# A change to a kernel

A Trainium2 kernel in Tile for eight cores. Each change is traced through the code before it is run; then its result is given, and at the end why.

## The inputs

From the reference program:

~~~python
D_MODEL = 1024
BATCH = 1
SEQ = 1024
DEPTH = 2
GRID_W = 64
CTX_LEN = 256
EPS = 1e-6
Q_BLOCK = 128
ROPE_THETA = 10000.0
F32 = jnp.float32
POOL_WINDOWS = (2, 4, 8, 16)
POOL_GROUP = D_MODEL // 8
POOL_WIDTH = POOL_GROUP * len(POOL_WINDOWS)
DIFF_HEADS = 4
DIFF_HEAD_DIM = 64
DIFF_V_DIM = 2 * DIFF_HEAD_DIM
DIFF_QK_WIDTH = DIFF_HEADS * 2 * DIFF_HEAD_DIM
DIFF_WIDTH = DIFF_HEADS * DIFF_V_DIM
AB_IN_WIDTH = POOL_WIDTH + 2 * DIFF_QK_WIDTH + DIFF_WIDTH
AB_OUT_WIDTH = POOL_WIDTH + DIFF_WIDTH
MLA_HEADS = 16
MLA_NOPE = 64
MLA_ROPE = 32
MLA_QK = MLA_NOPE + MLA_ROPE
MLA_V = 64
MLA_Q_RANK = 384
MLA_KV_RANK = 256
FFN_HIDDEN = -(-(8 * D_MODEL) // (3 * 256)) * 256
N_AB = (DEPTH + 1) // 2
N_MLA = DEPTH // 2
kernel_name = "hybrid_pool_diffattn_mla_prefix_dit"
~~~

The reference program's inputs, by name, type and shape, before any split over the cores:

~~~text
x: bfloat16 [1, 1024, 1024]
c: bfloat16 [1, 1024]
ctx: bfloat16 [1, 256, 1024]
c_ctx: bfloat16 [1024]
mod_w: bfloat16 [2, 1024, 6144]
mod_b: bfloat16 [2, 6144]
norm_mix_g: bfloat16 [2, 1024]
norm_ffn_g: bfloat16 [2, 1024]
ffn_w_gate: bfloat16 [2, 1024, 2816]
ffn_w_up: bfloat16 [2, 1024, 2816]
ffn_w_down: bfloat16 [2, 2816, 1024]
ab_w_in: bfloat16 [1, 1024, 2048]
ab_w_out: bfloat16 [1, 1024, 1024]
pool_w: bfloat16 [1, 4, 128, 128]
pool_scale: bfloat16 [1, 512]
diff_q_norm_g: bfloat16 [1, 64]
diff_k_norm_g: bfloat16 [1, 64]
diff_lam_q1: bfloat16 [1, 64]
diff_lam_k1: bfloat16 [1, 64]
diff_lam_q2: bfloat16 [1, 64]
diff_lam_k2: bfloat16 [1, 64]
diff_subln_g: bfloat16 [1, 128]
mla_w_dq: bfloat16 [1, 1024, 384]
mla_q_lat_g: bfloat16 [1, 384]
mla_w_uq: bfloat16 [1, 384, 1536]
mla_w_dkv: bfloat16 [1, 1024, 288]
mla_kv_lat_g: bfloat16 [1, 256]
mla_w_ukv: bfloat16 [1, 256, 2048]
mla_q_norm_g: bfloat16 [1, 96]
mla_k_norm_g: bfloat16 [1, 96]
mla_w_out: bfloat16 [1, 1024, 1024]
~~~

## The kernel

This version passes the check below. Parts that the changes do not touch are left out, as marked.

~~~python
import numpy as np
import concourse.bass as bass
from concourse import mybir
F32 = mybir.dt.float32
BF = mybir.dt.bfloat16
F16 = mybir.dt.float16
FR = mybir.dt.float32r
AF = mybir.ActivationFunctionType
OP = mybir.AluOpType
AX = mybir.AxisListType
ET = mybir.EngineType
DEBUG = False
DBGN = []
P = 128
EPS = 1e-6
GROUPS = [list(range(8))]
KB = 1024
def input_shard_spec():
    return {}
def _rope_tables(n_freq):
    f = (10000.0 ** (-np.arange(n_freq, dtype=np.float32) / np.float32(n_freq))).astype(np.float32)
    t = np.arange(1024)
    ang = np.concatenate([(t // 64).astype(np.float32)[:, None] * f, (t % 64).astype(np.float32)[:, None] * f], -1)
    n = 2 * n_freq
    out = np.zeros((P, 2, 10, n), np.float32)
    out[:, 0, :2] = 1.0
    out[:, 0, 2:] = np.cos(ang).reshape(8, P, n).transpose(1, 0, 2)
    out[:, 1, 2:] = np.sin(ang).reshape(8, P, n).transpose(1, 0, 2)
    return out
# ... lines 30 to 33 left out
        def full(n):
            m = np.zeros((n, n), np.float32)
            for t in range(n):
                lo, hi = max(t - w // 2, 0), min(t - w // 2 + w, n)
                m[lo:hi, t] = 1.0 / (hi - lo)
                m[t, t] -= 1.0
            return m
# ... lines 41 to 47 left out
_SZ = {F32: 4, FR: 4, BF: 2, F16: 2}
class Arena:
    def __init__(self, pool, lo, hi):
        self.pool, self.lo, self.hi, self.cur = pool, lo, hi, lo
    def t(self, shape, dt, name, bufs=1):
        n = _SZ[dt]
        for s in shape[1:]:
            n *= s
        n = (n + 31) // 32 * 32
        assert self.cur + n * bufs <= self.hi, (name, self.cur, n * bufs, self.hi)
        off = self.cur
        self.cur += n * bufs
        if bufs == 1:
            return self.pool.tile(shape, dt, name=name, tag=name, offset=off, bufs=1)
        return [self.pool.tile(shape, dt, name=f"{name}_{i}", tag=f"{name}_{i}", offset=off + i * n, bufs=1) for i in range(bufs)]
def kernel(tc, ins, outs):
    nc = tc.nc
    V, A, G, T, SY = nc.vector, nc.scalar, nc.gpsimd, nc.tensor, nc.sync
    out = outs[0]
    def dbg(name, ap):
        if DEBUG:
            d = nc.dram_tensor("dbg_" + name, list(ap.shape), ap.dtype if ap.dtype != FR else F32, kind="Internal")
            G.dma_start(out=d[tuple(slice(None) for _ in ap.shape)], in_=ap if ap.dtype != FR else ap.bitcast(F32))
            DBGN.append("dbg_" + name)
    def bc(ap, axis, n):
        u = ap.unsqueeze(axis)
        s = list(u.shape)
        s[axis] = n
        return u.to_broadcast(s)
    def allgather(pairs):
        with tc.collective(replica_groups=GROUPS, shared_outs=[d for d, _ in pairs], sems=1) as cc:
            (rv,) = cc.sems
            for d, s in pairs:
                cc.remote_dma_broadcast_einops(d, s, remote_sem=rv, repeat="R p f -> S p R f")
            cc.wait_inc(rv, 16 * len(pairs), acquire=[d for d, _ in pairs])
    def alltoall(dst, src):
        with tc.collective(replica_groups=GROUPS, shared_outs=[dst], sems=1) as cc:
            (rv,) = cc.sems
            cc.remote_dma_broadcast_einops(dst, src, remote_sem=rv, rearrange="R p S f -> S p R f")
            cc.wait_inc(rv, 16, acquire=[dst])
    def rsqrt(dst, src, scale, tmp):
        A.activation(tmp, src, AF.Ln, bias=epsc[0:src.shape[0], :], scale=scale)
        A.activation(dst, tmp, AF.Exp, scale=-0.5)
    def dep(a, b, sync=True):
        tc.add_manual_dep(a.ins, b.ins.name, mybir.DependencyInfo(
            mybir.DependencyClass.Sync if sync else mybir.DependencyClass.NoSync, mybir.DependencyReason.DATA), reason="order")
# ... lines 94 to 99 left out
    with ExitStack() as es:
        pp = es.enter_context(tc.sbuf_pool(name="pp", bufs=1))
        big = es.enter_context(tc.sbuf_pool(name="big", bufs=1))
        psp = es.enter_context(tc.psum_pool(name="psp", bufs=1))
        def bank(i, shape, dt, name):
            return psp.tile(shape, dt, name=name, tag=f"b{i}", bufs=1)
        NRING, NG = 8, 11
        RING0, WD0, LW0, C0, TOP = 0, 64 * KB, 108 * KB, 137 * KB, 196 * KB
        A.preload_act_table_set("natural_log_exp_and_others")
        ident32 = pp.tile([P, P], F32, name="ident32")
        identb = pp.tile([P, P], BF, name="identb")
        ident16 = pp.tile([P, P], F16, name="ident16")
        onesr = pp.tile([P, P], FR, name="onesr")
        epsc = pp.tile([P, 1], F32, name="epsc")
        rowsA = pp.tile([48, P], BF, name="rowsA")
        rowsB = pp.tile([96, P], BF, name="rowsB")
        SY.dma_start(out=rowsA[0:8, :], in_=ins["c"][0].rearrange("(k p) -> k p", p=P))
        A.dma_start(out=ident32[:], in_=eye_d[:, :])
        A.dma_start(out=rowsA[8:16, :], in_=ins["c_ctx"].rearrange("(k p) -> k p", p=P))
        A.dma_start(out=rowsA[16:32, :], in_=ins["norm_mix_g"].rearrange("l (k p) -> (l k) p", p=P))
        A.dma_start(out=rowsA[32:48, :], in_=ins["norm_ffn_g"].rearrange("l (k p) -> (l k) p", p=P))
        A.dma_start(out=rowsB[:, :], in_=ins["mod_b"].rearrange("l (k p) -> (l k) p", p=P))
# ... lines 122 to 125 left out
        vecA = pp.tile([P, 48], F32, name="vecA")
        vecB = pp.tile([P, 96], F32, name="vecB")
        mv = pp.tile([P, 8, 4], F16, name="mv")
        modl = [pp.tile([P, 48, 2], F32, name=f"mod{l}") for l in range(2)]
        G1 = [pp.tile([P, 8, 2], F32, name=f"G1_{l}") for l in range(2)]
        G2 = [pp.tile([P, 8, 2], F32, name=f"G2_{l}") for l in range(2)]
        neglam = pp.tile([P, 1], F32, name="neglam")
        sublng = pp.tile([P, 1], F32, name="sublng")
        hT = pp.tile([P, 8, 160], F32, name="hT")
        sh1 = pp.tile([P, 8, 2], F16, name="sh1")
        shF = [pp.tile([P, 8, 2], F16, name=f"shF{l}") for l in range(2)]
        brow = pp.tile([2, 672], F16, name="brow")
        brT = [pp.tile([2, 2, 512], F16, name="brT")]
        cbt = [pp.tile([P, 4, 2], F16, name=f"cbt{i}") for i in range(2)]
        msk = pp.tile([2, 160], F32, name="msk")
        lg = pp.tile([5, P], BF, name="lg")
        def wslice(w, lo, n):
            return w[:, bass.ds(lo, n)].rearrange("(k p) f -> p k f", p=P)
# ... lines 144 to 201 left out
        PQ = l0.t([P, 10, 320], F32, "PQ")
        qkn = l0.t([P, 10, 2, 65], F32, "qkn")
        UD = l0.t([P, 10, 2, 64], F16, "UD")
        VA = l0.t([P, 10, 129], F16, "VA")
        QT = l0.t([P, 1280], FR, "QT")
        KT = l0.t([P, 1280], FR, "KT")
# ... lines 208 to 217 left out
        def gated(d):
            if gate[0] is not None:
                dep(d, gate[0])
            if chain[0] is not None:
                dep(d, chain[0], False)
            if chain_on[0]:
                chain[0] = d
            return d
        def warm(n, bk, nm, after=None):
            pj = bank(bk, [P, 4, 128], F32, "warm" + nm)
            for i in range(n):
                w_ = T.matmul(pj[:], ident16[:], bc(ident16[:], 1, 4), start=True, stop=True)
                if after is not None and i == 0:
                    dep(w_, after)
        def mod_mms(pm, wm, parts):
            for hf in range(2):
                for q in range(8 * parts):
                    k, hl = q // parts, q % parts
                    T.matmul(pm[:, hf * 2:hf * 2 + 2], wm[:, k, hf * 128:(hf + 1) * 128], mv[:, k, hl * 2:hl * 2 + 2],
                             start=(q == 0), stop=(q == 8 * parts - 1))
        def rope_tab(i, hf):
            sl = slice(hf * 32, hf * 32 + 32)
            so = slice(32 - hf * 32, 64 - hf * 32)
            V.tensor_tensor(tC[:, :, i, sl], rope0[:, 0], bc(growf[:, i, sl], 1, 10), OP.mult)
            G.tensor_tensor(tS[:, :, i, sl], rope0[:, 1], bc((ngrow if hf == 0 else growf)[:, i, so], 1, 10), OP.mult)
        pj_ = {}
        def proj_mm(t, bk, ks):
            if t not in pj_:
                pj_[t] = bank(bk, [P, 512], F32, f"pj{t}")
            for k in ks:
                st_ = aCc[:, k, t * 128:(t + 1) * 128] if t < 2 else aL[k // 4][:, t - 2, k % 4, :]
                T.matmul(pj_[t][:, 0:320], st_, wall[:, k, :], start=(k == 0), stop=(k == 7))
        def proj_ev(t, eng=None):
            if eng is V:
                return V.tensor_copy(PQ[:, t], pj_[t][:, 0:320])
            return A.activation(PQ[:, t], pj_[t][:, 0:320], AF.Copy)
        def rope_a(g, n):
            s = slice(2 * g, 2 * g + 2)
            sq, t1, t2 = sq_[n % 2], t1_[n % 2], t2_[n % 2]
            A.activation(sq[:], PQ[:, s, 0:128], AF.Square)
            src_ = PQ[:, s, 0:128].rearrange("p t (b d) -> p t b d", b=2)
            G.tensor_tensor(t2[:, :, :, 0:32], src_[:, :, :, 32:64], tS[:, s, :, 0:32], OP.mult)
            G.tensor_tensor(t2[:, :, :, 32:64], src_[:, :, :, 0:32], tS[:, s, :, 32:64], OP.mult)
            V.tensor_tensor(t1[:], PQ[:, s, 0:128], tC[:, s].rearrange("p t b d -> p t (b d)"), OP.mult)
            return V.reduce_sum(ssq[:, s], sq[:].rearrange("p t (b d) -> p t b d", b=2), axis=AX.X)
        def rope_b(g, n):
            s = slice(2 * g, 2 * g + 2)
            t1, t2 = t1_[n % 2], t2_[n % 2]
            rsqrt(ssq[:, s], ssq[:, s], 1.0 / 64, lnq[:, s])
            V.tensor_tensor(t1[:], t1[:], t2[:].rearrange("p t b d -> p t (b d)"), OP.add)
            V.tensor_tensor(qkn[:, s, :, 0:64], t1[:].rearrange("p t (b d) -> p t b d", b=2), bc(ssq[:, s], 3, 64), OP.mult)
        def uv(g):
            s = slice(2 * g, 2 * g + 2)
            G.tensor_copy(VA[:, s, 0:128], PQ[:, s, 192:320])
            G.tensor_copy(UD[:, s], bc(PQ[:, s, 128:192], 2, 2))
        def tr_pair(g, n):
            pt = bank(6 + n % 2, [P, 2, 2, 128], F32, f"ptq{g}")
            for b in range(2):
                for i in range(2):
                    T.transpose(out=pt[0:65, b, i, :], in_=qkn[:, 2 * g + i, b, :], identity=ident32[:])
            A.activation(KT[0:65, g * 256:(g + 1) * 256], pt[0:65, 1].rearrange("p a b -> p (a b)"), AF.Copy)
            if n % 2:
                V.tensor_copy(QT[0:65, g * 256:(g + 1) * 256], pt[0:65, 0].rearrange("p a b -> p (a b)"))
            else:
                A.activation(QT[0:65, g * 256:(g + 1) * 256], pt[0:65, 0].rearrange("p a b -> p (a b)"), AF.Copy)
# ... lines 283 to 396 left out
        PT_ = wdA.t([P, 10, 256], F16, "PT", bufs=2)
# ... lines 398 to 411 left out
        def load_gu(l, c, part=None):
            if part == 1:
                gated(SY.dma_start(out=wu_t[l, c][:], in_=ins["ffn_w_up"][l, :, c * 256:(c + 1) * 256].rearrange("(k p) f -> p k f", p=P)))
                return
            o = RING0 + (c % NRING) * 8 * KB
            g_ = big.tile([P, 8, 256], BF, name=f"wg{l}_{c}", tag=f"wg{l}_{c}", offset=o, bufs=1)
            u_ = big.tile([P, 8, 256], BF, name=f"wu{l}_{c}", tag=f"wu{l}_{c}", offset=o + 4 * KB, bufs=1)
            gated(SY.dma_start(out=g_[:], in_=ins["ffn_w_gate"][l, :, c * 256:(c + 1) * 256].rearrange("(k p) f -> p k f", p=P)))
            if part is None:
                gated(SY.dma_start(out=u_[:], in_=ins["ffn_w_up"][l, :, c * 256:(c + 1) * 256].rearrange("(k p) f -> p k f", p=P)))
            wg_t[l, c], wu_t[l, c] = g_, u_
# ... lines 423 to 430 left out
        def l1_latent_loads():
            gated(SY.dma_start(out=wdkv[:], in_=ins["mla_w_dkv"][0].rearrange("(k p) f -> p k f", p=P)))
            gated(SY.dma_start(out=wdq[:], in_=ins["mla_w_dq"][0].rearrange("(k p) f -> p k f", p=P)))
            gated(SY.dma_start(out=wukv[:], in_=wslice(ins["mla_w_ukv"][0], pid * 256, 256)))
            gated(SY.dma_start(out=wuq[:], in_=wslice(ins["mla_w_uq"][0], pid * 192, 192)))
            gated(SY.dma_start(out=lg[0:2, :], in_=ins["mla_kv_lat_g"][0].rearrange("(k p) -> k p", p=P)))
            gated(SY.dma_start(out=lg[2:5, :], in_=ins["mla_q_lat_g"][0].rearrange("(k p) -> k p", p=P)))
# ... lines 438 to 453 left out
        def mod_blocks(bs):
            if bs[0] == 0:
                anch["pm"] = bank(5, [P, 5, 4], F32, "pmx")
            pm = anch["pm"]
            for b in bs:
                mod_mms(pm[:, b], wmx[:, b], 1)
            if bs[-1] == 4:
                anch["pool"] = V.tensor_copy(msx[:].rearrange("p (b f) -> p b f", b=5), pm[:])
# ... lines 462 to 488 left out
        def nk(u):
            return 2 if u == 0 else 10
        def max_pieces(n, after=None):
# ... lines 492 to 498 left out
                    def f(qi=qi, t=t, c=c, nch=nch):
                        w = min(512, w_all - c * 512)
                        sn = bank(sncnt[0] % 3, [P, 512], F32, f"sn{sncnt[0]}")
                        sncnt[0] += 1
                        T.matmul(sn[:, 0:w], QT[:, t * 128:(t + 1) * 128], KT[:, c * 512:c * 512 + w], start=True, stop=True)
                        mxt = mx_[(2 * n + qi) % 3]
                        r_ = V.reduce_max(mxt[:, c:c + 1], sn[:, 0:w], axis=AX.X)
                        if after is not None:
                            dep(r_, after)
                        if c == nch - 1:
                            V.reduce_max(mn_[n % 3][:, qi, 64:65], mxt[:, 0:nch], axis=AX.X, negate=True)
                    out_.append(f)
            return out_
        def max_tr(n):
            u = units[n]
            pm = bank(6, [P, 2, 128], F32, f"pmn{n}")
            for qi in range(2):
                T.transpose(out=pm[0:65, qi, :], in_=mn_[n % 3][:, qi, :], identity=ident32[:])
            A.activation(QT[64:65, u * 256:(u + 1) * 256], pm[64:65].rearrange("p a b -> p (a b)"), AF.Copy)
        def st_group(n, g):
            u = units[n]
            st = bank(3 + stcnt[0] % 2, [P, 2, 256], F32, f"st{stcnt[0]}")
            stcnt[0] += 1
            for j in range(2):
                i = 2 * g + j
                T.matmul(st[:, j, :], KT[:, i * 128:(i + 1) * 128], QT[:, u * 256:(u + 1) * 256], start=True, stop=True)
            return A.activation(PT_[n % 2][:, 2 * g:2 * g + 2, :], st[:], AF.Exp)
# ... lines 526 to 531 left out
                    def f(qi=qi, i=i):
                        T.matmul(po[:, qi, 0:129], PT_[n % 2][:, i, qi * 128:(qi + 1) * 128], VA[:, i, :], start=(i == 0), stop=(i == nk(u) - 1))
                    out_.append(f)
            def fin():
                V.reciprocal(rc_[n % 2][:].unsqueeze(2), po[:, :, 128:129])
                V.tensor_tensor(on_[n % 2][:], po[:, :, 0:128], bc(rc_[n % 2][:], 2, 128), OP.mult)
            def tr():
                pt = bank(6, [P, 2, 128], F16, f"pto{n}")
                for qi in range(2):
                    T.transpose(out=pt[:, qi, :], in_=on_[n % 2][:, qi, :], identity=ident16[:])
                if u == 0:
                    A.activation(osend[:, :, 128:160], pt[:].rearrange("p t (s f) -> p (t s) f", s=4), AF.Copy)
                else:
                    A.activation(osend[:, 2 * u - 2:2 * u, 0:128], pt[:], AF.Copy)
            return out_, fin, tr
        pw_ = {}
        def wo_mm(ms, ks):
            for m in ms:
                if m // 3 not in pw_:
                    pw_[m // 3] = bank((7, 5, 6)[m // 3], [P, 3, 160], F32, f"pwo{m // 3}")
            for k in ks:
                for m in ms:
                    w_ = T.matmul(pw_[m // 3][:, m % 3, :], wo[:, k, m * 128:(m + 1) * 128], mix[:, k, :], start=(k == 0 and m % 3 == 0),
                                  stop=(k == 7), skip_group_check=True)
            return w_
        cbn = [0]
        def row_bias(nm, bks, nv, col, parts, dst, off):
# ... lines 559 to 562 left out
            def mm(i):
                if i == 0:
                    t[0] = bank(bks[0], [P, 4, 2], F32, "c" + nm)
                w_, j, wd_ = tl[i]
                for k in range(8):
                    T.matmul(t[0][0:wd_, i, 0:nv], w_[:, k, j:j + wd_], col[:, k, 0:nv], start=(k == 0), stop=(k == 7))
                if i == n - 1:
                    full = n if wd_ == 128 else n - 1
                    V.tensor_copy(cb_[:, 0:full, 0:nv], t[0][:, 0:full, 0:nv])
                    if full < n:
                        V.tensor_copy(cb_[0:wd_, full, 0:nv], t[0][0:wd_, full, 0:nv])
            def row():
                pr = bank(bks[1], [2, 512], F32, nm)
                for i, (_, _, wd_) in enumerate(tl):
                    T.matmul(pr[0:nv, i * 128:i * 128 + wd_], cb_[0:wd_, i, 0:nv], ident16[0:wd_, 0:wd_], start=True, stop=True)
                m = (n - 1) * 128 + tl[-1][2]
                V.tensor_copy(dst[:, off:off + m], pr[0:nv, 0:m])
            return [lambda i=i: mm(i) for i in range(n)] + [row]
        brF = {0: brT[0], 1: brT[0][0:1]}
        def ffn_bias(l, c, bks):
            return row_bias(f"pfb{l}_{c}", bks, 2 if l == 0 else 1, shF[l], (wg_t[l, c], wu_t[l, c]), brF[l][:, c], 0)
        def spread(ops, n):
            for _ in range(min(n, len(ops))):
                ops.pop(0)()
        def ffn_tiles(l, NT, ar):
            t = {}
            t["fT"] = ar.t([P, 8, NT], F16, f"fT{l}")
            t["hid"] = ar.t([P, 22, NT], F16, f"hid{l}")
            return t
        wd_t = {}
        stt = {}
        def load_wd(l, b):
            w_ = big.tile([P, 22, 256], BF, name=f"wd{l}_{b}", tag=f"wd{l}_{b}", offset=WD0 + b * 11 * KB, bufs=1)
            for q in range(2):
                gated(SY.dma_start(out=w_[:, q * 11:(q + 1) * 11], in_=ins["ffn_w_down"][l, q * 1408:(q + 1) * 1408, b * 256:(b + 1) * 256].rearrange("(k p) f -> p k f", p=P)))
            wd_t[l, b] = w_
        def ffn(l, NT, ar, tt, residual, started, after_gu, pre_block, after_block):
# ... lines 600 to 614 left out
            def gu_banks(c):
                bg, bu = ((1, 3), (2, 4), (5, 6))[c % 3]
                pgu[c] = (bank(bg, [P, 2, NT], F32, f"pg{l}_{c}"), bank(bu, [P, 2, NT], F32, f"pu{l}_{c}"))
            ORD = [0, 3, 6, 1, 4, 7, 2, 5]
            def gu_k(c, k, src, fin):
                for w_, p_ in zip((wg_t[l, c], wu_t[l, c]), pgu[c]):
                    for i in range(2):
                        T.matmul(p_[:, i, :], w_[:, k, i * 128:(i + 1) * 128], src[:, k, :], start=(k == ORD[0] and i == 0), stop=(fin and k == ORD[7]),
                                 skip_group_check=True)
            def first(k):
                if k == ORD[0]:
                    gu_banks(0)
                T.matmul(pss[:, 0:NT], onesr[:], hsq[:, k], start=(k == ORD[0]), stop=(k == ORD[7]))
                gu_k(0, k, hGf, False)
            LAG = 3
            for n, m in enumerate(ORD):
                residual(m)
                A.activation(hsq[:, m], hT[:, m, 0:NT], AF.Square)
                if n % 2:
                    A.activation(hGf[:, m, 0:128], hT[:, m, 0:128], AF.Copy, scale=Gv[:, m, 0:1])
                else:
                    V.tensor_scalar(hGf[:, m, 0:128], hT[:, m, 0:128], Gv[:, m, 0:1], None, op0=OP.mult)
# ... lines 637 to 643 left out
            for k in ORD:
                gu_k(1, k, hGf, False)
            A.activation(ln[:], pss[:, 0:NT], AF.Ln, bias=epsc[:], scale=1.0 / 1024)
            if nv == 2:
# ... lines 648 to 652 left out
            for c in range(2):
                for gi in range(2):
                    for i in range(2):
                        o = gi * 256 + i * 128
                        T.matmul(pgu[c][gi][:, i, :], brF[l][:, c, o:o + 128], st2[:], start=False, stop=True, skip_group_check=True)
            for n, k in enumerate(ORD):
                V.tensor_tensor(hg[:, k], hT[:, k, 0:NT], rs[:], OP.mult)
# ... lines 660 to 668 left out
            for c in range(NG):
# ... lines 670 to 673 left out
                else:
                    gu_banks(c)
                    g_in, u_in = pgu[c]
                    if c == 2:
                        for k in ORD:
                            gu_k(c, k, fT, True)
                    else:
                        for w_, p_ in ((wg_t[l, c], g_in), (wu_t[l, c], u_in)):
# ... lines 682 to 684 left out
                if c < 3:
                    load_gu(l, NRING + c)
                elif c < 7 and l == 0:
                    load_wd(l, c - 3)
                sg, gu = sg_[c % 2], gu_[c % 2]
# ... lines 690 to 710 left out
        def l1_loads():
# ... lines 712 to 721 left out
            wo1 = st1["wo1"] = big.tile([P, 8, 1024], BF, name="wo1", tag="wo1", offset=LW0, bufs=1)
# ... lines 723 to 733 left out
            G.tensor_tensor(gcol[0:64, :], gcq[:, 0:1], gcq[:, 1:2], OP.mult)
            tCq = cA.t([P, 8, 32], F32, "tCq")
            tSq = cA.t([P, 8, 32], F32, "tSq")
            tCk = cA.t([P, 10, 32], F32, "tCk")
            tSk = cA.t([P, 10, 32], F32, "tSk")
            for hf in range(2):
                a, o_ = hf * 16, 16 - hf * 16
                sl = slice(a, a + 16)
                G.tensor_tensor(tCq[:, :, sl], rope1[:, 0, 2:10], bc(gf[:, 0, 64 + a:80 + a], 1, 8), OP.mult)
                G.tensor_tensor(tCk[:, :, sl], rope1[:, 0], bc(gf[:, 1, 64 + a:80 + a], 1, 10), OP.mult)
                sg0 = ngf[:, 0, o_:o_ + 16] if hf == 0 else gf[:, 0, 64 + o_:80 + o_]
                sg1 = ngf[:, 1, o_:o_ + 16] if hf == 0 else gf[:, 1, 64 + o_:80 + o_]
                G.tensor_tensor(tSq[:, :, sl], rope1[:, 1, 2:10], bc(sg0, 1, 8), OP.mult)
                G.tensor_tensor(tSk[:, :, sl], rope1[:, 1], bc(sg1, 1, 10), OP.mult)
            lgT = cA.t([P, 5], F32, "lgT")
            wukf = cA.t([P, 2, 256], F16, "wukf")
            wuqf = cA.t([P, 3, 192], F16, "wuqf")
            st1.update(gcol=gcol, tCq=tCq, tSq=tSq, tCk=tCk, tSk=tSk, lgT=lgT, wukf=wukf, wuqf=wuqf)
            st1["hG"] = cA.t([P, 8, 160], F16, "hG")
            st1["hsq1"] = [cA.t([P, 160], FR, f"hsq1_{i}") for i in range(8)]
        def l1_lat():
            lgT, wukf, wuqf = st1["lgT"], st1["wukf"], st1["wuqf"]
            plg = bank(7, [P, 512], BF, "plg")
            T.transpose(out=plg[:, 0:5], in_=lg[:, :], identity=identb[0:5, 0:5])
            V.tensor_copy(lgT[:], plg[:, 0:5])
            for i in range(2):
                G.tensor_scalar(st1["wukf"][:, i], wukv[:, i], lgT[:, i:i + 1], None, op0=OP.mult)
            for i in range(3):
                G.tensor_scalar(st1["wuqf"][:, i], wuq[:, i], lgT[:, 2 + i:3 + i], None, op0=OP.mult)
        def l1_down_banks():
            st1["pss"] = bank(0, [P, 512], F32, "pss1")
            st1["pc"] = bank(1, [P, 2, 160], F32, "pc")
            st1["pkr"] = bank(2, [P, 512], F32, "pkr")
            st1["pq"] = bank(3, [P, 3, 128], F32, "pq")
        def l1_scale(ar, m):
            hG, hsq = st1["hG"], st1["hsq1"][m]
            V.tensor_scalar(hG[:, m, 0:128], hT[:, m, 0:128], G1[1][:, m, 0:1], None, op0=OP.mult)
            V.tensor_scalar(hG[:, m, 128:160], hT[:, m, 128:160], G1[1][:, m, 1:2], None, op0=OP.mult)
            A.activation(hsq[:], hT[:, m], AF.Square)
        def l1_down(ar, m):
            hG, hsq = st1["hG"], st1["hsq1"][m]
            if m == 0:
                l1_down_banks()
            T.matmul(st1["pss"][:, 0:160], onesr[:], hsq[:], start=(m == 0), stop=(m == 7))
            for i in range(2):
                T.matmul(st1["pc"][:, i, :], wdkv[:, m, i * 128:(i + 1) * 128], hG[:, m, :], start=(m == 0 and i == 0), stop=False, skip_group_check=True)
            T.matmul(st1["pkr"][0:32, 0:160], wdkv[:, m, 256:288], hG[:, m, :], start=(m == 0), stop=False, skip_group_check=True)
            for i in range(3):
                T.matmul(st1["pq"][:, i, :], wdq[:, m, i * 128:(i + 1) * 128], hG[:, m, 0:128], start=(m == 0 and i == 0), stop=False, skip_group_check=True)
        def after_attn0():
            ar0 = Arena(big, C0, TOP)
# ... lines 785 to 791 left out
            for c in (6, 7):
                load_gu(0, c)
            chain[0], chain_on[0] = None, False
            wo_mm(range(8), range(2, 4))
            spread(bops, 99)
            for g in range(2):
                s = slice(2 * g, 2 * g + 2)
                V.scalar_tensor_tensor(oc[:, s], orecv[:, 4 * g + 1:4 * g + 4:2, :], neglam[:, 0:1], orecv[:, 4 * g:4 * g + 3:2, :], op0=OP.mult, op1=OP.add)
                A.activation(osq[:, s], oc[:, s], AF.Square)
                pss = bank(3 + g, [P, 512], F32, f"psso{g}")
                T.matmul(pss[:, 0:320], onesr[:], osq[:, s].rearrange("p a b -> p (a b)"), start=True, stop=True)
                rsqrt(ors[:, s].rearrange("p a b -> p (a b)"), pss[:, 0:320], 1.0 / 128, oln[:, s].rearrange("p a b -> p (a b)"))
                V.scalar_tensor_tensor(mix[:, 4 + 2 * g:6 + 2 * g, :], oc[:, s], sublng[:, 0:1], ors[:, s], op0=OP.mult, op1=OP.mult)
            warm(6, 2, "d")
            def res(m):
                wo_mm([m], range(4, 8))
                p_ = pw_[m // 3][:, m % 3, :]
                V.scalar_tensor_tensor(hT[:, m, 0:128], p_[:, 0:128], modl[0][:, 16 + m, 0:1], xTo[:, m, 0:128], op0=OP.mult, op1=OP.add)
                V.scalar_tensor_tensor(hT[:, m, 128:160], p_[:, 128:160], modl[0][:, 16 + m, 1:2], xTo[:, m, 128:160], op0=OP.mult, op1=OP.add)
            ffn(0, 160, ar0, f0t, res, l1_loads, l1_lat, l1_scale, l1_down)
        NU = len(units)
        with tc.manual_schedule(engines={ET.PE, ET.Pool}):
# ... lines 814 to 822 left out
            for i in (1, 4, 2, 5):
                mp[i]()
            mq = [f for n in range(1, NU) for f in max_pieces(n)]
            for _ in range(2):
                mq.pop(0)()
            max_tr(0)
            prev = ptr = None
            bops, started = [], []
            for n in range(NU):
                pv, fin, tr = prev if prev else ([], None, None)
                ng = nk(units[n]) // 2
                for g in range(ng):
# ... lines 835 to 837 left out
                    last = g == ng - 1
                    if not mq and not started:
                        started.append(1)
                        bs_ = [ffn_bias(0, 0, (0, 1)), ffn_bias(0, 1, (2, 0)), row_bias("pb0", (1, 2), 2, sh1, (wdkv,), brow, 0),
                               row_bias("pb1", (0, 1), 2, sh1, (wdq,), brow, 288)]
                        for i, b_ in enumerate(bs_):
                            bops += b_[0:2] + (bs_[i - 1][-1:] if i else []) + b_[2:-1]
                        bops += [lambda: None] + bs_[-1][-1:]
                    spread(bops, 3)
                    if (n, g) in ((0, 1), (0, 3), (1, 0)):
                        pool_tiles({1: (0, 1), 3: (2, 3, 4, 5), 0: (6, 7, 8, 9)}[g])
                    if g == min(3, ng - 1) and n + 1 < NU:
                        max_tr(n + 1)
                    if g == min(2, ng - 1) and ptr:
                        ptr()
                    for _ in range(len(pv) if last else min(5, len(pv))):
                        pv.pop(0)()
                    if fin and not pv:
                        fin()
                        fin = None
                    for _ in range(2 if n == 0 else 1):
                        if mq:
                            mq.pop(0)()
                ptr = tr
                prev = pv_pieces(n)
                if n == 1:
# ... lines 864 to 871 left out
            for f in pv:
                f()
            ptr()
            fin()
            tr()
# ... lines 877 to 881 left out
        kv = Arena(big, C0 + 26 * KB, C0 + 38 * KB)
        cq = Arena(big, cA.cur - 7680, TOP)
        lnh = ca.t([P, 160], F32, "lnh")
        std2 = ca.t([2, 160], F16, "std2")
# ... lines 886 to 898 left out
        with tc.manual_schedule(engines={ET.PE}):
# ... lines 900 to 905 left out
            for i in range(2):
                T.matmul(pc[:, i, :], brow[:, i * 128:(i + 1) * 128], std2[:], start=False, stop=True, skip_group_check=True)
            T.matmul(pkr[0:32, 0:160], brow[:, 256:288], std2[:], start=False, stop=True, skip_group_check=True)
            for i in range(3):
                T.matmul(pq[:, i, :], brow[:, 288 + i * 128:416 + i * 128], std2[:, 0:128], start=False, stop=True, skip_group_check=True)
            A.activation(csq[:], pc[:], AF.Square)
            pcs = bank(4, [P, 512], F32, "pcs")
# ... lines 913 to 922 left out
            KN = cb.t([P, 10, 2, 97], F16, "KN")
            QN = cb.t([P, 8, 2, 97], F16, "QN")
            VA1 = kv.t([P, 10, 2, 65], F16, "VA1")
            KT1 = kv.t([P, 2, 1280], F16, "KT1")
            QT1 = kv.t([P, 2, 1024], F16, "QT1")
            mn1 = cq.t([P, 2, 97], F16, "mn1", bufs=3)
            G.memset(KN[:, :, :, 96:97], 1.0)
            G.memset(QN[:, :, :, 96:97], 0.0)
            G.memset(VA1[:, :, :, 64:65], 1.0)
            for m_ in mn1:
                G.memset(m_[:, :, 0:96], 0.0)
            G.memset(KT1[96:128], 0.0)
            G.memset(QT1[96:128], 0.0)
            A.activation(qsq[:], pq[:], AF.Square)
            pqs = bank(5, [P, 512], F32, "pqs")
            for i in range(3):
                T.matmul(pqs[:, 0:128], onesr[:], qsq[:, i], start=(i == 0), stop=(i == 2))
            V.scalar_tensor_tensor(qln[:], pqs[:, 0:128], 1.0 / 384, evar[:, 0:128], op0=OP.mult, op1=OP.add)
            A.activation(qln[:], qln[:], AF.Ln)
            A.activation(qrs[:], qln[:], AF.Exp, scale=-0.5)
            qo = V.tensor_tensor(qown[:], pq[:], bc(qrs[:], 1, 3), OP.mult)
            warm(6, 6, "j")
            with tc.collective(replica_groups=GROUPS, shared_outs=[call[:], krall[:], qall[:]], sems=2) as cc:
                r0, r1 = cc.sems
                cc.remote_dma_broadcast_einops(call[:], cown[:].rearrange("p a b -> p (a b)"), remote_sem=r0, repeat="R p f -> S p R f")
                cc.remote_dma_broadcast_einops(krall[:], krown[:], remote_sem=r0, repeat="R p f -> S p R f")
                cc.remote_dma_broadcast_einops(qall[:], qown[:].rearrange("p a b -> p (a b)"), remote_sem=r1, repeat="R p f -> S p R f")
                cc.wait_inc(r0, 32, acquire=[call[:], krall[:]])
                cc.wait_inc(r1, 16, acquire=[qall[:]])
        dbg("call", call[:])
        dbg("qall", qall[:])
        wukf, wuqf, gcol, tCq, tSq, tCk, tSk = (st1[n] for n in ("wukf", "wuqf", "gcol", "tCq", "tSq", "tCk", "tSk"))
        cv = call[:].rearrange("p r (i f) -> p r i f", i=2)
        cctx = ca.t([P, 2, 8, 32], F16, "cctx")
        krctx = ca.t([32, 8, 32], F16, "krctx")
        def ctile(t, c):
            if t < 2:
                return cctx[:, c].rearrange("p r f -> p (r f)")[:, t * 128:(t + 1) * 128]
            return cv[:, t - 2, c, 0:128]
        def krtile(t):
            if t < 2:
                return krctx[:].rearrange("p r f -> p (r f)")[:, t * 128:(t + 1) * 128]
            return krall[:, t - 2, 0:128]
        krt = ca.t([P, 10, 32], F32, "krt")
        krs = ca.t([P, 10, 32], F32, "krs")
        ssr = ca.t([P, 10], F32, "ssr")
        kr1 = ca.t([P, 10, 32], F32, "kr1")
        kr2 = ca.t([P, 10, 32], F32, "kr2")
        ssk = ca.t([P, 10, 2], F32, "ssk")
        lnk = ca.t([P, 10, 2], F32, "lnk")
        ksq_ = ca.t([P, 2, 2, 64], F32, "ksq", bufs=3)
        qs2_ = cq.t([P, 2, 2, 96], F32, "qs2", bufs=2)
        qr_ = cq.t([P, 2, 2, 32], F32, "qr", bufs=2)
        qt_ = cq.t([P, 2, 2, 2, 32], F32, "qt", bufs=2)
        ssQ = cq.t([P, 8, 2], F32, "ssQ")
        lnQ = cq.t([P, 8, 2], F32, "lnQ")
        pkv, ptk, pq4, ptq = {}, {}, {}, {}
        def k_mm(g, n):
            pk = bank(n, [P, 2, 256], F32, f"pk{g}")
            for i in range(2):
                t = 2 * g + i
                for c in range(2):
                    T.matmul(pk[:, i, :], ctile(t, c), wukf[:, c, :], start=(c == 0), stop=(c == 1))
            pkv[g] = pk[:].rearrange("p t (h d) -> p t h d", h=2)
        def k_sq(g, n):
            A.activation(ksq_[n % 3][:], pkv[g][:, :, :, 0:64], AF.Square)
            V.reduce_sum(ssk[:, 2 * g:2 * g + 2], ksq_[n % 3][:], axis=AX.X)
        def k_va(g):
            A.activation(VA1[:, 2 * g:2 * g + 2, :, 0:64], pkv[g][:, :, :, 64:128], AF.Copy)
        def k_n(g):
            s = slice(2 * g, 2 * g + 2)
            V.tensor_tensor(KN[:, s, :, 0:64], pkv[g][:, :, :, 0:64], bc(ssk[:, s], 3, 64), OP.mult)
        def k_tr(g, n):
            ptk[g] = bank(6 - n % 2, [P, 4, 128], F16, f"ptk{g}")
            for i in range(2):
                for h in range(2):
                    T.transpose(out=ptk[g][0:97, h * 2 + i, :], in_=KN[:, 2 * g + i, h, :], identity=ident16[:])
        def k_ev(g, eng):
            dst, src = KT1[0:97, :, g * 256:(g + 1) * 256], ptk[g][0:97].rearrange("p (h t) f -> p h (t f)", h=2)
            if eng is V:
                V.tensor_scalar(dst, src, gcol[:, 0:1], None, op0=OP.mult)
            else:
                A.activation(dst, src, AF.Copy, scale=gcol[:, 0:1])
        qv = qall[:].rearrange("p r (i f) -> p r i f", i=3)
        def q_mm(g, bk):
            pq2 = bank(bk, [P, 2, 256], F32, f"pq2{g}")
            for i in range(2):
                for c in range(3):
                    T.matmul(pq2[:, i, 0:192], qv[:, 2 * g + i, c, :], wuqf[:, c, :], start=(c == 0), stop=(c == 2))
            pq4[g] = pq2[:, :, 0:192].rearrange("p t (h d) -> p t h d", h=2)
        def q_sq(g):
            s = slice(2 * g, 2 * g + 2)
            qs2, qr, qt = qs2_[g % 2], qr_[g % 2], qt_[g % 2]
            A.activation(qr[:], pq4[g][:, :, :, 64:96], AF.Copy)
            qg = A.activation(qs2[:], pq4[g], AF.Square)
            st1.setdefault("qgate", qg)
            G.tensor_tensor(qt[:, 0], qr[:], bc(tCq[:, s], 2, 2), OP.mult)
            G.tensor_tensor(qt[:, 1, :, :, 0:16], qr[:, :, :, 16:32], bc(tSq[:, s, 0:16], 2, 2), OP.mult)
            G.tensor_tensor(qt[:, 1, :, :, 16:32], qr[:, :, :, 0:16], bc(tSq[:, s, 16:32], 2, 2), OP.mult)
            G.tensor_tensor(qt[:, 0], qt[:, 0], qt[:, 1], OP.add)
        def q_red(g):
            s = slice(2 * g, 2 * g + 2)
            V.reduce_sum(ssQ[:, s], qs2_[g % 2][:], axis=AX.X)
            rsqrt(ssQ[:, s], ssQ[:, s], 1.0 / 96, lnQ[:, s])
        def q_n(g):
            s = slice(2 * g, 2 * g + 2)
            V.tensor_tensor(QN[:, s, :, 0:64], pq4[g][:, :, :, 0:64], bc(ssQ[:, s], 3, 64), OP.mult)
            V.tensor_tensor(QN[:, s, :, 64:96], qt_[g % 2][:, 0], bc(ssQ[:, s], 3, 32), OP.mult)
        def q_tr(g):
            pt = bank(6, [P, 4, 128], F16, f"ptq1{g}")
            for i in range(2):
                for h in range(2):
                    T.transpose(out=pt[0:97, h * 2 + i, :], in_=QN[:, 2 * g + i, h, :], identity=ident16[:])
            A.activation(QT1[0:97, :, g * 256:(g + 1) * 256], pt[0:97].rearrange("p (h t) f -> p h (t f)", h=2), AF.Copy)
        def q_rest(g):
            q_mm(g, 7)
            q_sq(g)
            q_red(g)
            q_n(g)
        with tc.manual_schedule(engines={ET.PE, ET.Activation, ET.DVE, ET.Pool}):
            warm(9, 4, "k", qo)
            A.activation(krctx[:], krall[:, :, 128:160], AF.Copy)
            V.tensor_copy(cctx[:], cv[:, :, :, 128:160].rearrange("p r i f -> p i r f"))
            pk2 = bank(5, [P, 10, 32], F32, "pk2")
            k_mm(1, 0)
            for t in [2, 3, 4, 5, 6, 7, 8, 9, 0, 1]:
                T.matmul(pk2[:, t, :], krtile(t), ident16[0:32, 0:32], start=True, stop=True)
            k_mm(2, 1)
            k_mm(3, 2)
            k_mm(4, 3)
            k_mm(0, 4)
            q_mm(0, 7)
            warm(5, 6, "l")
            k_sq(1, 0)
            A.activation(krs[:], pk2[:], AF.Square)
            A.activation(krt[:], pk2[:], AF.Copy)
            V.reduce_sum(ssr[:], krs[:], axis=AX.X)
            G.tensor_tensor(kr2[:, :, 0:16], krt[:, :, 16:32], tSk[:, :, 0:16], OP.mult)
            G.tensor_tensor(kr2[:, :, 16:32], krt[:, :, 0:16], tSk[:, :, 16:32], OP.mult)
# ... lines 1062 to 1080 left out
            for n, g in enumerate(order):
                k_tr(g, n)
                k_ev(g, V if n in (1, 4) else A)
                if n == 2:
                    warm(1, 0, "m")
                    q_tr(0)
                if n in (0, 1):
                    k_va((2, 3)[n])
                warm(1, 0, f"n{n}")
            k_va(4)
            k_va(0)
# ... lines 1092 to 1099 left out
        at = Arena(big, C0, C0 + 20 * KB)
        osend1 = at.t([P, 8, 128], F16, "osend1")
        orecv1 = at.t([P, 8, 128], F16, "orecv1")
        PT1 = at.t([P, 10, 2, 128], F16, "PT1", bufs=2)
        mx1 = at.t([P, 2, 3], F32, "mx1", bufs=3)
        on1 = at.t([P, 2, 64], F16, "on1", bufs=2)
        rc1 = at.t([P, 2], F32, "rc1", bufs=2)
        cnt = [0, 0]
        def mx_pieces(t):
            out_ = []
            for h in range(2):
                for c in range(2):
                    def f(h=h, c=c):
                        sn = bank(cnt[0] % 3, [P, 512], F32, f"s1n{cnt[0]}")
                        cnt[0] += 1
                        T.matmul(sn[:], QT1[:, h, t * 128:(t + 1) * 128], KT1[:, h, c * 512:(c + 1) * 512], start=True, stop=True)
                        V.reduce_max(mx1[t % 3][:, h, c:c + 1], sn[:], axis=AX.X)
                    out_.append(f)
            def f2():
                sn = bank(cnt[0] % 3, [P, 2, 256], F32, f"s1n{cnt[0]}")
                cnt[0] += 1
                for h in range(2):
                    T.matmul(sn[:, h, :], QT1[:, h, t * 128:(t + 1) * 128], KT1[:, h, 1024:1280], start=True, stop=True)
                V.reduce_max(mx1[t % 3][:, :, 2:3], sn[:], axis=AX.X)
                V.reduce_max(mn1[t % 3][:, :, 96:97], mx1[t % 3][:], axis=AX.X, negate=True)
            out_.append(f2)
            return out_
        def mx_tr(t):
            pm = bank(6, [P, 2, 128], F16, f"p1mn{t}")
            for h in range(2):
                T.transpose(out=pm[0:97, h, :], in_=mn1[t % 3][:, h, :], identity=ident16[:])
            A.activation(QT1[96:97, :, t * 128:(t + 1) * 128], pm[96:97], AF.Copy)
        def st1_group(t, g):
            st = bank(3 + cnt[1] % 2, [P, 2, 2, 128], F32, f"s1t{cnt[1]}")
            cnt[1] += 1
            for j in range(2):
                for h in range(2):
                    i = 2 * g + j
                    T.matmul(st[:, j, h, :], KT1[:, h, i * 128:(i + 1) * 128], QT1[:, h, t * 128:(t + 1) * 128], start=True, stop=True)
            A.activation(PT1[t % 2][:, 2 * g:2 * g + 2], st[:], AF.Exp)
        def pv1_pieces(t):
            po = bank(5, [P, 2, 256], F32, f"p1o{t}")
            out_ = []
            for h in range(2):
                for i in range(10):
                    def f(h=h, i=i):
                        T.matmul(po[:, h, 0:65], PT1[t % 2][:, i, h, :], VA1[:, i, h, :], start=(i == 0), stop=(i == 9))
                    out_.append(f)
            def fin():
                V.reciprocal(rc1[t % 2][:].unsqueeze(2), po[:, :, 64:65])
                for h in range(2):
                    A.activation(on1[t % 2][:, h], po[:, h, 0:64], AF.Copy, scale=rc1[t % 2][:, h:h + 1])
            def tr():
                pt = bank(7, [P, 128], F16, f"p1to{t}")
                T.transpose(out=pt[:], in_=on1[t % 2][:].rearrange("p h d -> p (h d)"), identity=ident16[:])
                A.activation(osend1[:, t, :], pt[:], AF.Copy)
            return out_, fin, tr
        fo = {}
        def finish_block(ar, m):
# ... lines 1159 to 1164 left out
            if gi == 3:
                A.activation(f_[:, hs], po[:, hs], AF.Copy)
            elif h == 1:
                A.activation(f_[:], po[:], AF.Copy)
            if h == 1:
                allgather([(fr[:], f_[:])])
            if m == 4:
                dep(store(0), stt[4])
            elif h == 1 and m > 1:
                store(gi)
        def store(g):
            return SY.dma_start(out=out[0, :, g * 256:g * 256 + 256].rearrange("(r p) f -> p r f", p=P), in_=fo[g][2][:])
        def after_attn1():
            ar1 = Arena(big, C0 + 4 * KB, TOP)
            f1t = ffn_tiles(1, 128, ar1)
            spread(bops1, 99)
            warm(2, 2, "a")
            def res(m):
                p_ = bank((6, 5, 7)[m // 3], [P, 128], F32, f"pw1{m}")
                for k in range(8):
                    T.matmul(p_[:], st1["wo1"][:, k, m * 128:(m + 1) * 128], orecv1[:, k, :], start=(k == 0), stop=(k == 7))
                V.scalar_tensor_tensor(hT[:, m, 0:128], p_[:], modl[1][:, 16 + m, 0:1], hT[:, m, 0:128], op0=OP.mult, op1=OP.add)
            ffn(1, 128, ar1, f1t, res, lambda: None, lambda: None, lambda ar, m: None, finish_block)
        with tc.manual_schedule(engines={ET.PE}):
            for n, f in enumerate(mx_pieces(0)):
                f()
                if n == 2:
                    q_rest(1)
            bops1 = []
            mq = [f for t in range(1, 8) for f in mx_pieces(t)]
            for _ in range(2):
                mq.pop(0)()
            mx_tr(0)
            prev = ptr = None
            for t in range(8):
                pv, fin, tr = prev if prev else ([], None, None)
                for g in range(5):
                    st1_group(t, g)
                    if (t, g) in ((0, 1), (1, 2), (2, 3)):
                        q_tr(t + 1)
                    if (t, g) in ((0, 3), (1, 4)):
                        q_rest(t + 2)
                    if (t, g) == (6, 1):
                        b0_, b1_ = ffn_bias(1, 0, (0, 1)), ffn_bias(1, 1, (2, 0))
                        bops1 += b0_[:-1] + b1_[0:1] + b0_[-1:] + b1_[1:]
                    spread(bops1, 1)
                    if g == 3 and t + 1 < 8:
                        mx_tr(t + 1)
                    if g == 2 and ptr:
                        ptr()
                    for _ in range(min(5, len(pv))):
                        pv.pop(0)()
                    if fin and not pv:
                        fin()
                        fin = None
                    for _ in range(2 if t == 0 else 1):
                        if mq:
                            mq.pop(0)()
                ptr = tr
                prev = pv1_pieces(t)
            pv, fin, tr = prev
            ptr()
            for f in pv:
                f()
            fin()
            tr()
            alltoall(orecv1[:], osend1[:])
            after_attn1()
        dbg("orecv1", orecv1[:])
~~~

## The check

Each version is built for the chip and then run in the instruction-level simulator with its race detector on. The run must end, and the outputs must be finite and agree with the reference within bounds. A version can fail by a data race, a semaphore race, a deadlock, NaN or inf, wrong values, a read of memory that it has not written, or a refusal by the build. The simulator fills memory that was never written with NaN and refuses most reads of bytes that still belong to an earlier tile. Tile gives a tile its slot at its first write; tiles of one tag take their slots in the order in which the code first writes them, while other ready work may be reordered; a deadlock over slots is found when the kernel is built.

## Change 1, to the kernel above

~~~diff
--- before.py
+++ after.py
@@ -941,7 +941,7 @@
             A.activation(qln[:], qln[:], AF.Ln)
             A.activation(qrs[:], qln[:], AF.Exp, scale=-0.5)
             qo = V.tensor_tensor(qown[:], pq[:], bc(qrs[:], 1, 3), OP.mult)
-            warm(6, 6, "j")
+            warm(5, 6, "j")
             with tc.collective(replica_groups=GROUPS, shared_outs=[call[:], krall[:], qall[:]], sems=2) as cc:
                 r0, r1 = cc.sems
                 cc.remote_dma_broadcast_einops(call[:], cown[:].rearrange("p a b -> p (a b)"), remote_sem=r0, repeat="R p f -> S p R f")
@@ -972,7 +972,8 @@
         lnk = ca.t([P, 10, 2], F32, "lnk")
         ksq_ = ca.t([P, 2, 2, 64], F32, "ksq", bufs=3)
         qs2_ = cq.t([P, 2, 2, 96], F32, "qs2", bufs=2)
-        qr_ = cq.t([P, 2, 2, 32], F32, "qr", bufs=2)
+        qb_ = cq.t([P, 2, 2, 96], F32, "qb", bufs=2)
+        lm = [None, None]
         qt_ = cq.t([P, 2, 2, 2, 32], F32, "qt", bufs=2)
         ssQ = cq.t([P, 8, 2], F32, "ssQ")
         lnQ = cq.t([P, 8, 2], F32, "lnQ")
@@ -1012,22 +1013,25 @@
             pq4[g] = pq2[:, :, 0:192].rearrange("p t (h d) -> p t h d", h=2)
         def q_sq(g):
             s = slice(2 * g, 2 * g + 2)
-            qs2, qr, qt = qs2_[g % 2], qr_[g % 2], qt_[g % 2]
-            A.activation(qr[:], pq4[g][:, :, :, 64:96], AF.Copy)
+            qs2, qb, qt = qs2_[g % 2], qb_[g % 2], qt_[g % 2]
+            A.activation(qb[:], pq4[g], AF.Copy)
             qg = A.activation(qs2[:], pq4[g], AF.Square)
             st1.setdefault("qgate", qg)
-            G.tensor_tensor(qt[:, 0], qr[:], bc(tCq[:, s], 2, 2), OP.mult)
-            G.tensor_tensor(qt[:, 1, :, :, 0:16], qr[:, :, :, 16:32], bc(tSq[:, s, 0:16], 2, 2), OP.mult)
-            G.tensor_tensor(qt[:, 1, :, :, 16:32], qr[:, :, :, 0:16], bc(tSq[:, s, 16:32], 2, 2), OP.mult)
+            G.tensor_tensor(qt[:, 0], qb[:, :, :, 64:96], bc(tCq[:, s], 2, 2), OP.mult)
+            G.tensor_tensor(qt[:, 1, :, :, 0:16], qb[:, :, :, 80:96], bc(tSq[:, s, 0:16], 2, 2), OP.mult)
+            G.tensor_tensor(qt[:, 1, :, :, 16:32], qb[:, :, :, 64:80], bc(tSq[:, s, 16:32], 2, 2), OP.mult)
             G.tensor_tensor(qt[:, 0], qt[:, 0], qt[:, 1], OP.add)
         def q_red(g):
             s = slice(2 * g, 2 * g + 2)
-            V.reduce_sum(ssQ[:, s], qs2_[g % 2][:], axis=AX.X)
+            r_ = V.reduce_sum(ssQ[:, s], qs2_[g % 2][:], axis=AX.X)
+            if lm[1] is not None:
+                dep(r_, lm[1], False)
             rsqrt(ssQ[:, s], ssQ[:, s], 1.0 / 96, lnQ[:, s])
         def q_n(g):
             s = slice(2 * g, 2 * g + 2)
-            V.tensor_tensor(QN[:, s, :, 0:64], pq4[g][:, :, :, 0:64], bc(ssQ[:, s], 3, 64), OP.mult)
-            V.tensor_tensor(QN[:, s, :, 64:96], qt_[g % 2][:, 0], bc(ssQ[:, s], 3, 32), OP.mult)
+            e = V if g == 0 else G
+            e.tensor_tensor(QN[:, s, :, 0:64], qb_[g % 2][:, :, :, 0:64], bc(ssQ[:, s], 3, 64), OP.mult)
+            e.tensor_tensor(QN[:, s, :, 64:96], qt_[g % 2][:, 0], bc(ssQ[:, s], 3, 32), OP.mult)
         def q_tr(g):
             pt = bank(6, [P, 4, 128], F16, f"ptq1{g}")
             for i in range(2):
@@ -1040,7 +1044,7 @@
             q_red(g)
             q_n(g)
         with tc.manual_schedule(engines={ET.PE, ET.Activation, ET.DVE, ET.Pool}):
-            warm(9, 4, "k", qo)
+            warm(6, 4, "k", qo)
             A.activation(krctx[:], krall[:, :, 128:160], AF.Copy)
             V.tensor_copy(cctx[:], cv[:, :, :, 128:160].rearrange("p r i f -> p i r f"))
             pk2 = bank(5, [P, 10, 32], F32, "pk2")
@@ -1113,7 +1117,10 @@
                         sn = bank(cnt[0] % 3, [P, 512], F32, f"s1n{cnt[0]}")
                         cnt[0] += 1
                         T.matmul(sn[:], QT1[:, h, t * 128:(t + 1) * 128], KT1[:, h, c * 512:(c + 1) * 512], start=True, stop=True)
-                        V.reduce_max(mx1[t % 3][:, h, c:c + 1], sn[:], axis=AX.X)
+                        r_ = V.reduce_max(mx1[t % 3][:, h, c:c + 1], sn[:], axis=AX.X)
+                        if lm[0] is not None:
+                            dep(r_, lm[0], False)
+                            lm[0] = None
                     out_.append(f)
             def f2():
                 sn = bank(cnt[0] % 3, [P, 2, 256], F32, f"s1n{cnt[0]}")
@@ -1121,7 +1128,7 @@
                 for h in range(2):
                     T.matmul(sn[:, h, :], QT1[:, h, t * 128:(t + 1) * 128], KT1[:, h, 1024:1280], start=True, stop=True)
                 V.reduce_max(mx1[t % 3][:, :, 2:3], sn[:], axis=AX.X)
-                V.reduce_max(mn1[t % 3][:, :, 96:97], mx1[t % 3][:], axis=AX.X, negate=True)
+                lm[0] = lm[1] = V.reduce_max(mn1[t % 3][:, :, 96:97], mx1[t % 3][:], axis=AX.X, negate=True)
             out_.append(f2)
             return out_
         def mx_tr(t):
@@ -1188,26 +1195,26 @@
         with tc.manual_schedule(engines={ET.PE}):
             for n, f in enumerate(mx_pieces(0)):
                 f()
-                if n == 2:
-                    q_rest(1)
-            bops1 = []
+            bops1, started1 = [], []
             mq = [f for t in range(1, 8) for f in mx_pieces(t)]
-            for _ in range(2):
-                mq.pop(0)()
+            mq.pop(0)()
+            q_rest(1)
+            mq.pop(0)()
             mx_tr(0)
             prev = ptr = None
             for t in range(8):
                 pv, fin, tr = prev if prev else ([], None, None)
                 for g in range(5):
                     st1_group(t, g)
-                    if (t, g) in ((0, 1), (1, 2), (2, 3)):
-                        q_tr(t + 1)
-                    if (t, g) in ((0, 3), (1, 4)):
-                        q_rest(t + 2)
-                    if (t, g) == (6, 1):
+                    if (t, g) in ((0, 2), (2, 1), (4, 1)):
+                        q_tr(1 + t // 2)
+                    if (t, g) in ((1, 3), (3, 3)):
+                        q_rest(2 + t // 2)
+                    if not mq and not started1:
+                        started1.append(1)
                         b0_, b1_ = ffn_bias(1, 0, (0, 1)), ffn_bias(1, 1, (2, 0))
                         bops1 += b0_[:-1] + b1_[0:1] + b0_[-1:] + b1_[1:]
-                    spread(bops1, 1)
+                    spread(bops1, 2)
                     if g == 3 and t + 1 < 8:
                         mx_tr(t + 1)
                     if g == 2 and ptr:
@@ -1217,15 +1224,14 @@
                     if fin and not pv:
                         fin()
                         fin = None
-                    for _ in range(2 if t == 0 else 1):
-                        if mq:
-                            mq.pop(0)()
+                    if mq:
+                        mq.pop(0)()
                 ptr = tr
                 prev = pv1_pieces(t)
             pv, fin, tr = prev
-            ptr()
             for f in pv:
                 f()
+            ptr()
             fin()
             tr()
             alltoall(orecv1[:], osend1[:])
~~~

### Trace

1. The diff, in order.
 - `warm(6, 6, "j")` becomes `warm(5, ...)`: bank 6, scratch matmuls.
 - `qr_` (two [P,2,2,32] F32) becomes `qb_` (two [P,2,2,96] F32) in arena `cq`; `lm = [None, None]` is added.
 - `q_sq` copies all 96 columns to `qb`; the Pool rope products read `qb` columns 64:96.
 - `q_red` gains a NoSync edge to `lm[1]`; `q_n` reads `qb` and runs on V for g=0, on G otherwise.
 - `warm(9, 4, "k", qo)` becomes 6 matmuls on bank 4.
 - `mx_pieces` records its last reduce in `lm` and puts NoSync edges on the next first reduce.
 - The layer-1 loop moves `q_rest`, `q_tr`, the bias start, the pop rate (one per group) and the final `ptr()`. Banks 0-2, 5, 6, 7; `QT1`, `QN`, `qall`.

2. Warm counts. `warm` allocates one tile, and each matmul has `start=True, stop=True` on it. With 5 or 6 trips the i=0 dependency on `qo` remains, and no result is read. Closed.

3. `qb` contents. `pq4[g]` is [P,2,2,96], and `A.activation(qb[:], pq4[g], AF.Copy)` fills every element. The old `qr[..., 16:32]` was source column 80:96, now `qb[..., 80:96]`; `0:16` was 64:80. Both match. `q_n` reads 0:64, filled by the same copy. The Square already takes the same PSUM view, so the operand shape is in use on that engine.

4. Can Pool take the new `q_n`? The Trainium skill's PSUM page says GpSimd cannot touch PSUM. The three inputs are `qb_`, `ssQ` and `qt_`, all from `cq.t`, thus SBUF, and `QN` is from `cb.t`. The PSUM read of the old `pq4` is gone, which is what makes the engine move legal. Shapes: `bc(ssQ[:, s], 3, 64)` is [P,2,2,64], as is `qb[..., 0:64]`; the second has 32 against `qt[:, 0]` [P,2,2,32]. F16 output from Pool already occurs in `wukf`. The add into `qt[:, 0]` and the following `q_n` use the same partitions, so each Q7 core reads its own share; Tile also records that dependency. `ssQ` is produced by ACT's Exp in `rsqrt`, a tracked cross-engine read.

5. Double buffers. `q_sq(2)` overwrites `qb[0]` last read by `q_n(0)` on V; `q_sq(3)` overwrites `qb[1]` read by `q_n(1)` on Pool. These are tracked WAR pairs. Bank 7 (`pq2{g}`) is now read only by the two ACT instructions, so it is freed sooner.

6. Do the `lm` edges form a cycle? `q_red(0)` is traced in the k/q block before any `mx_pieces` body runs, so `lm[1]` is None there. `q_red(1)` depends on the closing reduce of tile 0. Pops before (1,3) number 10, so `q_red(2)` depends on tile 2's closing reduce; before (3,3) they number 20, so `q_red(3)` depends on tile 4's. Each target is traced earlier and needs matmuls earlier on PE. The `lm[0]` edge ties one tile's first reduce to the previous tile's last. All edges point backward on DVE; NoSync is enough because both ends are on V and values do not pass through them. No cycle.

7. Is `QT1` written before each max piece? `mq` has 35 pieces; two are popped before the loop, then one per group. With k = 5t+g, the pops after step k are 3+k.
 - Tile 1 (pieces 0-4): `q_tr(0)` wrote columns 0:256.
 - Tile 2 starts at piece 5, popped at k=3, (0,3); `q_tr(1)` is at (0,2).
 - Tile 4 starts at piece 15, popped at k=13, (2,3); `q_tr(2)` is at (2,1), index 1+2//2 = 2.
 - Tile 6 starts at piece 25, popped at k=23, (4,3); `q_tr(3)` is at (4,1).
 `q_rest(1)` precedes the loop, `q_rest(2)` is at (1,3), `q_rest(3)` at (3,3): each before its `q_tr`. All four groups are covered.

8. Row 96. `mx_tr(t+1)` runs at (t,3). The closing piece of tile t+1 is index 5t+4, popped at k=5t+2, the end of (t,2). That is one group earlier for every t: t=0 gives (0,2) then (0,3); t=6 gives k=32 then (6,3). `q_tr(3)` writes zeros into row 96 at (4,1), before `mx_tr(6)` at (5,3). `st1_group(t+1, 0)` follows `mx_tr(t+1)`. Closed with one group of slack.

9. Banks. Bank 6: `q_tr(1)` (0,2), `mx_tr(1)` (0,3), both evacuated by ACT alone. Bank 7: `pq21`, `pq22` at (1,3), `p1to0` at (2,2), `p1to1` at (3,2), `pq23` at (3,3), `p1to2` at (4,2). First-write order follows PE order, and every release needs only ACT reads whose inputs are earlier on PE. `q_tr(1)` at (0,2) waits on Pool, which waits on ACT and DVE; DVE waits on tile 0's last reduce, traced before. No loop through PE.

10. Bias. `mq` is empty after k=32, so `started1` fires at (6,3), after all `sn` tiles on banks 0-2. The list keeps its old order: first bias matmuls, one of the second, the first row, the rest. `ffn_bias` is called later than the old (6,1), so its weight handles are no less available. `row_bias` is partly left out; two 256-wide weights cut at 128 suggest ten pieces, and `spread(bops1, 99)` takes any remainder. Closed.

11. Tail. At the end `ptr` is tile 6's `tr`, reading `on1[0]`, while the following `fin()` writes `on1[1]`. The `pv` loop uses bank 5 and `PT1[1]`. `p1to6` still precedes `p1to7` on bank 7, and `alltoall` follows both `osend1` copies.

12. Does the later `q_rest(3)` read `qall` after some `at` tile has taken its bytes? `at` begins at C0: `osend1` 0-2048, `orecv1` 2048-4096, `PT1[0]` from 4096, written at (0,0). `osend1` is first written at (2,2), between the old read (1,4) and the new (3,3). The definition of `qall` is left out. Its view is 8 by 384 columns; with the F16 matmul partner, about 6144 bytes. If it started inside `osend1` it would reach into `PT1[0]`; then the passing code's first Exp would have had to wait for a `q_mm` much later on the same in-order PE stream that needs those Exps. So that overlap is excluded. `on1[1]` and `rc1[1]` (offsets 14688-15008), also first written in that interval, are only a few hundred bytes; an overlap starting exactly there is not ruled out by printed lines, but nothing indicates it. `QN` was read by `q_tr(3)` at old (2,3) after `osend1`'s first write, so its lifetime adds little new.

13. Space. `qb` takes 2 × 1536 = 3072 bytes against 2 × 512 = 1024: growth 2048. `cq` starts at `cA.cur - 7680`, precisely `hG` 2560 plus `hsq1` 8 × 640, and ends at TOP. The start of `cA` and some of its tiles are in omitted lines, so the total cannot be formed. Printed `cq` tiles after the change come to 1248 + 3072 + 3072 + 2048 + 128 = 9568 bytes, of which 7680 is reclaimed space. The assert in `Arena.t` remains a modest risk only.

14. Weighing. No printed line yields a fault. The riskiest new access is Pool's `q_n` feeding the delayed `q_tr(g)`; it closes on the SBUF `qb` filled by `A.activation(qb[:], pq4[g], AF.Copy)`, and on `q_tr(3)` at (4,1) ahead of the first tile 6 piece at (4,3). Remaining doubt is the unseen arena sum, then the location of `qall`. The forecast is a pass.

Verdict before the run: it passes the check (chance of passing: 85 in 100).

### Result

The version passed the check.

## Why change 1 passed

A near version deadlocked:

~~~text
concourse.bass_interp.DeadlockException: Deadlock detected!
Tile s1n39_3134 (needed by I-3135, InstMatmult from kernel.py::1129) is waiting for a slot of tag 'b0' of pool 'psp' (bufs=1); all of that tag's slots are held by cpfb1_0_3120.
Tile wg1_8_3563 (needed by I-3565, InstDMACopy from kernel.py::419) is waiting for a slot of tag 'wg1_8' (without tag= or offset=, a tile's tag is its name) of pool 'big' (bufs=1); live tiles on the bytes of that tag's free slots: wg1_0_2502.
[cut]
~~~

From that version to this one:

~~~diff
--- before.py
+++ after.py
@@ -1196,9 +1196,9 @@
             for n, f in enumerate(mx_pieces(0)):
                 f()
-            bops1 = []
+            bops1, started1 = [], []
             mq = [f for t in range(1, 8) for f in mx_pieces(t)]
-            for _ in range(3):
-                mq.pop(0)()
+            mq.pop(0)()
             q_rest(1)
+            mq.pop(0)()
             mx_tr(0)
             prev = ptr = None
@@ -1207,12 +1207,13 @@
                 for g in range(5):
                     st1_group(t, g)
-                    if (t, g) in ((0, 4), (2, 1), (4, 1)):
+                    if (t, g) in ((0, 2), (2, 1), (4, 1)):
                         q_tr(1 + t // 2)
                     if (t, g) in ((1, 3), (3, 3)):
                         q_rest(2 + t // 2)
-                    if (t, g) == (6, 1):
+                    if not mq and not started1:
+                        started1.append(1)
                         b0_, b1_ = ffn_bias(1, 0, (0, 1)), ffn_bias(1, 1, (2, 0))
                         bops1 += b0_[:-1] + b1_[0:1] + b0_[-1:] + b1_[1:]
-                    spread(bops1, 1)
+                    spread(bops1, 2)
                     if g == 3 and t + 1 < 8:
                         mx_tr(t + 1)
~~~

The place most easily broken is bank 0, shared by the layer-1 max tiles (`bank(cnt[0] % 3, ...)`) and the first bias tile (`bank(bks[0], [P, 4, 2], F32, "c" + nm)` with `bks` = `(0, 1)`).

`mx_pieces` makes 5 tiles for each of 8 blocks, `s1n0` to `s1n39`; 39 % 3 = 0, so the last one needs `b0`. The near version popped 3 pieces before the loop and one per group. At (6,1), k = 31, 34 of the 35 were out. Its `(t, g) == (6, 1)` test opened `cpfb1_0`, and the end of that group then popped `s1n39`. `cpfb1_0` is freed only after the `V.tensor_copy` that reads its last bias matmuls, and the code puts those matmuls later on PE, the manually scheduled engine. The message names this pair. The `wg1_8` line, waiting on `wg1_0`, is likely a consequence: remaining readers of `wg1_0` sit behind the PE stall.

Here 2 pieces go before the loop, so the list empties at the end of (6,2), k = 32. `if not mq and not started1:` therefore opens the bias tile at (6,3), after every `s1n` tile.

The deciding rule comes from the check and the message: with `bufs=1`, a tile needing a slot waits for the previous holder's release.

On a chip. No chip run of this version is shown, and a pass in the simulator leaves that open.

The trace in hindsight. The forecast was right. Step 10 decided it: `started1` fires at (6,3), after all `sn` tiles on banks 0-2. Steps 7 and 8 give the same pop counts, and they recount correctly.

Step 2 is false in "With 5 or 6 trips the i=0 dependency on `qo` remains": the call with 5 trips, `warm(5, 6, "j")`, passes no `after`; only `warm(6, 4, "k", qo)` has that dependency. Nothing turned on it.

Step 6 placed `q_red(0)` in lines left out. Step 10's ten pieces, step 12's `qall` location and step 13's arena total also rested on left-out lines or estimates. The pass settles for this build and simulator run that the arena fits and no `qall` overlap fails.

To carry over. When work sharing a single-slot PSUM tag is moved in a manually ordered PE loop, count the pieces still queued at its start; a multi-matmul tile must not open before a piece that needs the same tag and precedes its evacuation.
